# A change to a kernel

A Trainium2 kernel in Tile. Each change is traced through the code before it is run; then its result is given, and at the end why.

## The inputs

From the reference program:

~~~python
D_MODEL = 2048
BATCH = 1
SEQ = 512
DEPTH = 2
GRID_W = 64
EPS = 1e-6
A_HEADS = 8
A_DK = 128
A_DV = 128
A_CHUNK = 64
CONV_W = 5
B_HEADS = 8
B_KV_HEADS = 2
B_HD = 128
Q_BLOCK = 128
ROPE_THETA = 10000.0
C_WIDTH = 2048
C_GROUPS = 16
C_CHUNK = 128
A_W = A_HEADS * A_DK
B_W = B_HEADS * B_HD
B_KV_W = B_KV_HEADS * B_HD
IN0_SIZES = (A_W, A_W, A_HEADS * A_DV, A_HEADS * A_DV, 4 * A_HEADS, B_W, B_KV_W, B_KV_W, B_W)
kernel_name = "hybrid_deltanet_gqa_gmlp_encoder"
_drawn_inputs = setup_inputs
def setup_inputs(seed: int = 0) -> dict:
    key = jax.random.key(seed)
    ks = jax.random.split(key, 20)
    ne = (DEPTH + 1) // 2
    no = DEPTH // 2
    f32 = jnp.float32
    def nrm(k, shape, scale):
        return jax.random.normal(k, shape, f32) * scale
    in0 = sum(IN0_SIZES)
    x = nrm(ks[0], (BATCH, SEQ, D_MODEL), 1.0)
    norm0_g = 1.0 + nrm(ks[1], (ne, D_MODEL), 0.02)
    w_in0 = nrm(ks[2], (ne, D_MODEL, in0), D_MODEL ** -0.5)
    conv0_w = nrm(ks[3], (ne, CONV_W, 3 * A_W), CONV_W ** -0.5)
    a_log0 = jnp.log(jax.random.uniform(ks[4], (ne, 2, A_HEADS), f32, 1.0, 16.0))
    dt = jnp.exp(jax.random.uniform(ks[5], (ne, 2, A_HEADS), f32, math.log(1e-3), math.log(1e-1)))
    dt_bias0 = dt + jnp.log(-jnp.expm1(-dt))
    a_onorm_g0 = 1.0 + nrm(ks[6], (ne, A_DV), 0.02)
    b_qnorm_g0 = 1.0 + nrm(ks[7], (ne, B_HD), 0.02)
    b_knorm_g0 = 1.0 + nrm(ks[8], (ne, B_HD), 0.02)
    w_out0 = nrm(ks[9], (ne, A_HEADS * A_DV + B_W, D_MODEL), (A_HEADS * A_DV + B_W) ** -0.5)
    norm1_g = 1.0 + nrm(ks[10], (no, D_MODEL), 0.02)
    w_in1 = nrm(ks[11], (no, D_MODEL, 3 * C_WIDTH), D_MODEL ** -0.5)
    c_ln_g1 = 1.0 + nrm(ks[12], (no, C_WIDTH), 0.02)
    c_ln_b1 = nrm(ks[13], (no, C_WIDTH), 0.02)
    c_ws1 = nrm(ks[14], (no, C_GROUPS, C_CHUNK, C_CHUNK), C_CHUNK ** -0.5)
    c_bs1 = 1.0 + nrm(ks[15], (no, C_GROUPS, C_CHUNK), 0.01)
    w_out1 = nrm(ks[16], (no, C_WIDTH, D_MODEL), C_WIDTH ** -0.5)
    return {"x": x, "norm0_g": norm0_g, "w_in0": w_in0, "conv0_w": conv0_w, "a_log0": a_log0,
            "dt_bias0": dt_bias0, "a_onorm_g0": a_onorm_g0, "b_qnorm_g0": b_qnorm_g0,
            "b_knorm_g0": b_knorm_g0, "w_out0": w_out0, "norm1_g": norm1_g, "w_in1": w_in1,
            "c_ln_g1": c_ln_g1, "c_ln_b1": c_ln_b1, "c_ws1": c_ws1, "c_bs1": c_bs1, "w_out1": w_out1}
def setup_inputs(seed=0):
    import zlib
    import numpy as np
    out = dict(_drawn_inputs(seed))
    spreads = {}
    factors = {'norm0_g': 3.696,
     'a_onorm_g0': 5.965,
     'b_qnorm_g0': 8.0,
     'b_knorm_g0': 8.0,
     'norm1_g': 3.789,
     'c_ln_g1': 8.0,
     'c_ln_b1': 8.0,
     'c_bs1': 8.0}
    for name, (base, spread) in spreads.items():
        noise = np.random.default_rng([zlib.crc32(name.encode()), seed]).standard_normal(out[name].shape)
        drawn = base * np.exp(spread * noise) if base else spread * noise
        out[name] = jnp.asarray(drawn.astype(out[name].dtype))
    for name, factor in factors.items():
        out[name] = (out[name] * factor).astype(out[name].dtype)
    return out
~~~

## The kernel

This version passes the check below. Parts that the changes do not touch are left out, as marked.

~~~python
from contextlib import ExitStack
import concourse.bass as bass
import concourse.tile as tile
from concourse import mybir
from concourse.masks import make_identity
from concourse._compat import with_exitstack
F32 = mybir.dt.float32
F32R = mybir.dt.float32r
AF = mybir.ActivationFunctionType
ALU = mybir.AluOpType
AX = mybir.AxisListType
P = 128
D = 2048
T = 512
NT = T // P
KT = D // P
H = 8
C = 64
NC = T // C
EPS = 1e-6
RSQ = 128.0 ** -0.5
@with_exitstack
def encoder(ctx: ExitStack, tc: tile.TileContext, x, norm0_g, w_in0, conv0_w, a_log0, dt_bias0,
# ... lines 24 to 28 left out
    wi0, wo0, wi1, wo1 = w_in0[0], w_out0[0], w_in1[0], w_out1[0]
    sb = ctx.enter_context(tc.tile_pool(name="sb", bufs=1))
    ps = ctx.enter_context(tc.tile_pool(name="ps", bufs=1, space=bass.MemoryType.PSUM))
    dr = ctx.enter_context(tc.tile_pool(name="dr", bufs=1, space=bass.MemoryType.DRAM))
    n_ = [0]
    def uid(s):
        n_[0] += 1
        return f"{s}_{n_[0]}"
    def big(s, shape, dt=F32):
        return sb.tile(shape, dt, tag="big", bufs=8, name=uid(s))
    def m4(s, shape, dt=F32):
        return sb.tile(shape, dt, tag="m4", bufs=6, name=uid(s))
    def st(s, shape, dt=F32):
        return sb.tile(shape, dt, tag="st", bufs=12, name=uid(s))
    def tiny(s, shape):
        return sb.tile(shape, F32, tag="tiny", bufs=8, name=uid(s))
    def acc(s="acc"):
        return ps.tile([P, 512], F32, tag="acc", bufs=4, name=uid(s))
    def aux(s="aux"):
        return ps.tile([P, 512], F32, tag="aux", bufs=2, name=uid(s))
    def chain(s="chain"):
        return ps.tile([P, 512], F32, tag="chain", bufs=2, name=uid(s))
    def cst(s, shape, dt=F32):
        return sb.tile(shape, dt, tag=s, bufs=1, name=s)
    mm = nc.tensor.matmul
    ident = cst("ident", [P, P])
    make_identity(nc, ident)
    nhalf = cst("nhalf", [P, 16])
    nc.gpsimd.memset(nhalf, -0.5)
    ones = cst("ones", [P, P])
    nc.gpsimd.memset(ones, 1.0)
    def rsqrt(o, i):
        nc.gpsimd.tensor_tensor(o, i, nhalf[: i.shape[0], : i.shape[1]], op=ALU.pow)
    def transpose(o, i, k=P):
        nc.tensor.transpose(out=o, in_=i, identity=ident[:k, :k])
    al_d = dr.tile([3, 16, T], F32, name="al_d")
    kv_d = dr.tile([T, 2, 1024], F32, name="kv_d")
    g1_d = dr.tile([2, H, 4, C, C], F32, name="g1_d")
    g2_d = dr.tile([2, H, 4, C, C], F32, name="g2_d")
    u_d = dr.tile([P, 2, C * C], F32, name="u_d")
    e_d = dr.tile([3, P, 1024], F32, name="e_d")
    o_d = dr.tile([2, T, 1024], F32, name="o_d")
    ag_d = dr.tile([T, 1024], F32, name="ag_d")
    bg_d = dr.tile([H, P, T], F32, name="bg_d")
    bq_d = dr.tile([T, 1024], F32, name="bq_d")
# ... lines 74 to 79 stand in the diff
        def add(self, gen, par=False, first=False):
            self.todo.insert(0 if first else len(self.todo), [gen, 0, par])
        def active(self):
            n = 1
            while n < min(self.width, len(self.todo)) and self.todo[n][2] and self.todo[n - 1][2]:
                n += 1
            return self.todo[:n]
        def busy(self):
            return any(z[1] <= 1 for z in self.active())
        def run(self, budget, w=1.0):
            for z in self.active():
                z[1] -= w
            self.credit = min(self.credit + budget, 1.0)
            while self.credit > 0:
                z = next((z for z in self.active() if z[1] < 0.35), None)
                if z is None:
                    self.credit = min(self.credit, 0.0)
                    return
                try:
                    c = next(z[0])
                except StopIteration:
                    self.todo.remove(z)
                    continue
                if c < 0:
                    z[1] = -c
                else:
                    self.credit -= c
        def drain(self):
            while self.todo:
                self.run(1.0)
# ... lines 110 to 116 stand in the diff
    def stored(key, wait=4):
        pend.append([wait, None, key, None])
    def tick(w=1.0):
        for z in pend:
            z[0] -= w
        while pend and pend[0][0] < 0.35:
            _, dst, src, eng = pend.pop(0)
            if dst is None:
                done.add(src)
            else:
                eng.dma_start(dst, src)
    def sub(w, dve):
        dve *= w
        tick(w)
        if front.busy() and back.busy():
            f = 0.75 if ("scan", 1) in done else 0.35 if len(front.todo) <= 4 else 0.45 if "W" in done else 0.55
            front.run(f * dve, w)
            back.run((1.0 - f) * dve, w)
        else:
# ... lines 136 to 141 stand in the diff
    group("A2", wi0, 3776, 352)
    for nm, c0 in (("K0", 1024), ("K1", 1536), ("Q0", 0), ("Q1", 512)):
        group(nm, wi0, c0, 512, True)
    cols_of = {"V0": (2048, 512, True), "V1": (2560, 512, True), "A0": (3072, 352, False), "A1": (3424, 352, False),
               "BQ0": (4128, 512, False), "BQ1": (4640, 512, False), "BKV": (5152, 512, False)}
    ORD = "V0 BQ0 V1 BQ1 BKV A0 A1".split()
    for nm in ORD:
        group(nm, wi0, *cols_of[nm])
    for nm, c0 in (("BG0", 5664), ("BG1", 6176)):
# ... lines 151 to 195 stand in the diff
        def part(i, b):
            last = i == i0 + KT - 1
            if tail is None or b < 3:
                part_(i, b, banks[b], slice(0, n))
                if last:
                    evac(b, banks[b])
                return
            for c, bank in ((0, banks[3]), (256, half)):
                part_(i, b, bank, slice(c, c + 256))
                if last:
                    tail(b, bank[:, 0:256], c)
        def part_(i, b, bank, cs):
            hi, lo = splits[i]
            ah, al = act(i - i0)
            f, l = i == i0, i == i0 + KT - 1
            s = slice(b * P, (b + 1) * P)
            pt = bank[:, :cs.stop - cs.start]
            if tr:
                mm(pt, lhsT=hi[:, s], rhs=ah, start=f, stop=False)
                mm(pt, lhsT=hi[:, s], rhs=al, start=False, stop=False)
                mm(pt, lhsT=lo[:, s], rhs=ah, start=False, stop=l)
            else:
                mm(pt, lhsT=ah[:, s], rhs=hi[:, cs], start=f, stop=False)
                mm(pt, lhsT=ah[:, s], rhs=lo[:, cs], start=False, stop=False)
                mm(pt, lhsT=al[:, s], rhs=hi[:, cs], start=False, stop=l)
        tl = LOOK + 1 if tail is not None else 0
        for i in range(i0, i0 + KT - tl):
            for z in range(LOOK + 1 if i else 1):
                split(i + z)
            if late is not None and i == i0 + 10:
                late()
            if func is not None and i == i0 + 12:
                warm(func)
            for b in range(4):
                if first is not None and (b == 2 or i == 0 and b == 1):
                    next(first, None)
                part(i, b)
                sub(n / 512, rate)
            splits.pop(i)
        if tl:
            ks = range(i0 + KT - tl, i0 + KT)
            for i in ks:
                split(i)
            for b in range(4):
# ... lines 240 to 245 stand in the diff
    rows = st("rows", [P, P])
    cvr = st("cvr", [P, P])
    def load_x(c0, n):
        for i in range(2):
            nc.sync.dma_start(xts[i][:, :, c0:c0 + n],
                              x2[i * 256:(i + 1) * 256, c0:c0 + n].rearrange("(t p) c -> p t c", p=P))
    for qi in range(2):
        raws[qi] = sb.tile([P, 2, 512], F32, tag="raw", bufs=3, name=uid("raw"))
    def load_half(k):
        _, w, c0, n, _ = groups[0]
        nc.scalar.dma_start(raws[k // 2][:, k % 2, :n], w[k * P:(k + 1) * P, c0:c0 + n])
    nc.scalar.dma_start(rows[0:16], norm0_g[0].rearrange("(k p) -> k p", p=P))
# ... lines 258 to 260 left out
    warm(AF.Silu)
    load_x(512, 256)
    load_raw(2)
    load_x(768, 256)
    load_x(1024, 512)
    load_x(1536, 512)
    nc.gpsimd.dma_start(rows[16:32], norm1_g[0].rearrange("(k p) -> k p", p=P))
    nc.gpsimd.dma_start(rows[32:48], c_bs1[0])
    nc.gpsimd.dma_start(rows[48:49], a_onorm_g0[0:1, :])
    nc.gpsimd.dma_start(cvr[0:120], conv0_w[0].rearrange("j (b p) -> (j b) p", p=P))
    cols = cst("cols", [P, 33])
# ... lines 272 to 277 stand in the diff
        pt = chain("xk") if k % 2 else aux("xk")
        for t in range(NT):
            transpose(pt[:, t * P:(t + 1) * P], xts[t // 2][:, t % 2, k * P:(k + 1) * P])
        g = gcol[:, k:k + 1]
        hi = hT_h[k // 8][:, k % 8, :]
        nc.scalar.activation(hi, pt, AF.Copy, scale=g)
        nc.vector.scalar_tensor_tensor(hT_l[k // 8][:, k % 8, :], pt, g, hi.bitcast(F32), ALU.mult, ALU.subtract)
    def x_sq(q, t):
        jk = m4("jk", [P, 512])
        nc.scalar.activation(jk, xts[t // 2][:, t % 2, q * 512:(q + 1) * 512], AF.Square, accum_out=ssx[:, t, q:q + 1])
    def busy_pe(n):
        pt = aux("idle")
        for _ in range(n):
            mm(pt[:, 0:P], lhsT=ones, rhs=ones, start=True, stop=True)
    AHEAD = 2
    busy_pe(5)
    pc = chain("pc")
    transpose(pc[:, 0:16], rows[0:16, :], 16)
    nc.vector.tensor_copy(gcol, pc[:, 0:16])
    busy_pe(2)
    split(0)
    x_turn(0)
    busy_pe(4)
    def start():
        x_turn(1)
        split(1)
        yield
        x_sq(0, 0)
        for k in range(1, KT):
            if k + AHEAD - 1 < KT:
                x_turn(k + AHEAD - 1)
            x_sq(k // 4, k % 4)
            if k < KT - 1:
# ... lines 311 to 317 stand in the diff
        transpose(pcol[:, 128:248], cvr[0:120, :], 120)
        nc.vector.tensor_copy(cols, pcol[:, 16:49])
        nc.vector.tensor_copy(taps, pcol[:, 128:248])
        yield
    def norm_row():
        dg = st("dg0", [P, NT, P])
        for t in range(NT):
            nc.vector.tensor_scalar(dg[:, t, :], ident, rs0[:, t:t + 1], None, ALU.mult)
        yield -3
        pt = aux()
        for t in range(NT):
            mm(pt[:, t * P:(t + 1) * P], lhsT=ones, rhs=dg[:, t, :], start=True, stop=True)
        nc.scalar.copy(rs0B, pt)
        yield 0.5
    def act_in(hs, ls):
        def f(k):
            return hs[k // 8][:, k % 8, :], ls[k // 8][:, k % 8, :]
        return f
    act0 = act_in(hT_h, hT_l)
    al_ps = []
    def evac_ag(c0, n):
        def f(t, pt):
            na = min(n, 1024 - c0)
            s = st("ag", [P, 352])
            nc.scalar.activation(s[:, :na], pt[:, :na], AF.Silu, scale=rs0[:, t:t + 1])
            spill(ag_d[t * P:(t + 1) * P, c0:c0 + na], s[:, :na])
            if n > na:
                if not al_ps:
                    al_ps.append(st("al", [P, NT, 64]))
                    nc.gpsimd.memset(al_ps[0], 0.0)
                nc.vector.tensor_scalar(al_ps[0][:, t, :].rearrange("p (g z) -> p g z", g=2)[:, :, 0:16],
                                        pt[:, na:na + 32].rearrange("p (g z) -> p g z", g=2), rs0[:, t:t + 1], None,
                                        ALU.mult)
# ... lines 351 to 357 left out
        nc.scalar.activation(v, s, AF.Copy, scale=tp(2))
# ... lines 359 to 369 left out
    def sumsq(src, h, z):
        nc.scalar.activation(z.rearrange("p (c e i) -> p c e i", e=2, i=C), src, AF.Square)
        yield -3
        pt = aux("ssq")
        for t in range(NT):
            transpose(pt[:, t * P:(t + 1) * P], z[:, t * P:(t + 1) * P])
        nc.vector.tensor_reduce(sstat[:, h, :], pt.rearrange("p (t d) -> p t d", t=NT), AX.X, ALU.add)
        yield 0.6
    def spill_nat(src4, j, h):
        yield -3
        pt = aux()
        for t in range(NT):
            transpose(pt[:, t * P:(t + 1) * P], src4(t))
        s = st("nat", [P, NT, P])
        nc.scalar.copy(s, pt.rearrange("p (t d) -> p t d", t=NT))
        yield -5
        nc.sync.dma_start(kv_d[:, j, h * P:(h + 1) * P].rearrange("(t p) d -> p t d", p=P), s)
    def force(key):
        n = 0
        while key not in done:
            n += 1
            assert n < 3000, key
            tick()
# ... lines 393 to 398 stand in the diff
    def conv_gen(kind, g, b, s):
        h = g * 4 + b
        yield from conv_gen_(kind, g, b, s)
        done.add((kind, h))
    def conv_gen_(kind, g, b, s):
        h = g * 4 + b
        if kind == "v":
            yield from conv_silu("v", 16 + h, s, s)
            yield from spill_nat(lambda t: s[:, t * P:(t + 1) * P], 1, h)
            return
        kv = kqT[g][:, b].rearrange("p (c e) i -> p c e i", e=4)
        dst = kv[:, :, 1:3, :] if kind == "k" else kv[:, :, 0::3, :]
        yield from conv_silu(kind, (8 if kind == "k" else 0) + h, s, dst)
        if kind == "q":
            yield from sumsq(dst, h, s)
        else:
            flat = kqT[g][:, b].rearrange("p c i -> p (c i)")
            yield from spill_nat(lambda t: flat[:, t * 256 + 64:t * 256 + 192], 0, h)
    def evac_conv(kind, g):
        def f(b, pt):
            s = st("cs", [P, T])
            nc.vector.tensor_mul(s, pt, rs0B)
            front.add(conv_gen(kind, g, b, s), True)
        return f
    def evac_bg(g):
        def f(b, pt):
            s = st("bg", [P, T])
            nc.vector.tensor_mul(s, pt, rs0B)
            spill(bg_d[g * 4 + b], s)
# ... lines 428 to 435 left out
    def batch():
# ... lines 437 to 446 left out
        pt = aux()
        for t in range(NT):
            transpose(pt[0:64, t * P:(t + 1) * P], al_ps[0][:, t, :])
        al = st("alr", [64, T])
# ... lines 451 to 464 left out
        for d in range(2):
            for e in range(2):
                q = d * 64 + e * 32
                src = al_d[:, d * 8:d * 8 + 8, :].rearrange("j h (c f) -> j h c f", f=P)[:, :, :, e * C:(e + 1) * C]
# ... lines 469 to 471 left out
        gam, eg, egl, c1, c3 = (bsA[:, i, :] for i in range(8, 13))
        e_, r_, s_, s2, p_, sp = (bsB[:, i, :] for i in range(2, 8))
# ... lines 474 to 476 left out
        nc.scalar.activation(e_, e_, AF.Exp, scale=-1.0)
# ... lines 478 to 512 left out
        for z, (r0, k0) in enumerate(blks):
# ... lines 514 to 523 left out
        for dq, _, _ in dqs:
# ... lines 525 to 527 left out
        for z, (r0, k0) in enumerate(blks):
# ... lines 529 to 593 left out
        for i, (src, _, _) in enumerate(tabs):
# ... lines 595 to 598 left out
        pt = aux()
# ... lines 600 to 604 left out
        for dst, src in ((um[f, h0, h0], W[f, 2]), (um[f, h1, h1], M[f, 1]), (um[b, h0, h0], M[b, 0]),
                         (um[b, h1, h1], W[b, 1])):
            nc.gpsimd.dma_start(dst, src)
        for i, (_, dst, sw) in enumerate(tabs):
# ... lines 609 to 621 left out
        at = [((slice(k0, k0 + B), slice(r0, r0 + B)), (slice(r0, r0 + B), slice(k0, k0 + B))) for r0, k0 in blks]
# ... lines 623 to 649 left out
    def merge(d, eb, dst):
        yield -4
        for w in (1, 0, 2):
            src = e_d[w, d * 64:d * 64 + 64, :].rearrange("q x -> (q x)").rearrange("(g p i) -> p g i", p=P, i=32)
# ... lines 654 to 656 left out
        src = eb[1]
        for w in range(2):
# ... lines 659 to 668 left out
            src = z
# ... lines 670 to 696 left out
    def scan():
# ... lines 698 to 709 left out
        def load(it):
            if it >= len(steps):
                return
            g, s = steps[it]
            cf, cb, rf, rb = halves(s)
            ta = TA[it % 2]
            kv = m4("kv", [P, 2, 512])
            for d, c, r in ((0, cf, rf), (1, cb, rb)):
                for w in range(2):
                    nc.sync.dma_start(ta[r, w, :, r], uv[d, c % 2, c // 2, w][:, g * 4:g * 4 + 4, :])
                nc.sync.dma_start(kv[r], kv_d[c * C:(c + 1) * C, :, g * 512:(g + 1) * 512])
            slab[it] = (ta, kv, st("ob", [P, 4, P]))
        def s1(it, b):
# ... lines 723 to 729 left out
            R = wk[:, 0, :]
# ... lines 731 to 751 left out
        def s3(it, b, pt, wk):
# ... lines 753 to 818 left out
        def f(t, pt):
            z = st("bq", [P, 512])
            nc.scalar.activation(z, pt, AF.Copy, scale=rs0[:, t:t + 1])
            spill(bq_d[t * P:(t + 1) * P, g * 512:(g + 1) * 512], z)
        return f
    def evac_bkv(t, pt):
# ... lines 825 to 827 left out
        vh = kTV[0][:, 2, t * 256:(t + 1) * 256]
# ... lines 829 to 857 left out
    def rope(i):
        w, _ = heads[i]
        tb = att[0]
# ... lines 861 to 914 left out
    def attention():
        N = H * NT
# ... lines 917 to 949 left out
        def turn(i):
            m, t = divmod(i, 2)
            p, _ = items.pop(i)
            if t == 0:
                pts[m] = [m4("pT", [P, NT, 256], F32R) for _ in range(2)]
            pp = aux("at")
            for k in range(NT):
                transpose(pp[:, k * P:(k + 1) * P], p[:, k * P:(k + 1) * P])
            pv = pp.rearrange("p (k q) -> p k q", k=NT)
            hi = pts[m][0][:, :, t * P:(t + 1) * P]
# ... lines 960 to 980 left out
        at = {}
# ... lines 982 to 996 left out
    def yb_in():
# ... lines 998 to 1001 left out
        def load():
            nonlocal ready
            while ready < H and ("yb", ready) in done:
                nc.sync.dma_start(yo[:, ready, :], yb_d[ready])
                nc.sync.dma_start(sg[:, ready, :], bg_d[ready])
                ready += 1
# ... lines 1008 to 1026 left out
    def ya_out(g):
# ... lines 1028 to 1031 left out
        def load(t):
            if t < NT:
                ld[t] = [st(z, [P, 4, P]) for z in ("of", "ob2", "ag2")]
                for z, src in zip(ld[t], (o_d[0], o_d[1], ag_d)):
                    nc.sync.dma_start(z, src[t * P:(t + 1) * P, gs].rearrange("p (h d) -> p h d", h=4))
        load(0)
        yield -8
        for t in range(NT):
# ... lines 1040 to 1052 left out
            r2 = tiny("ro2", [P, 4])
            rsqrt(r2, r)
            yield -2
            nc.vector.tensor_tensor(ag, ag, r2.unsqueeze(2).to_broadcast([P, 4, P]), op=ALU.mult)
# ... lines 1057 to 1061 left out
            pv = pt.rearrange("p (a t) -> p a t", a=4)
            hi = yaT[g][:, 0, :, ts]
            nc.scalar.activation(hi, pv, AF.Copy, scale=cols[:, 32:33])
            yield -1
            nc.vector.scalar_tensor_tensor(yaT[g][:, 1, :, ts], pv, cols[:, 32:33], hi.bitcast(F32), ALU.mult, ALU.subtract)
            yield 0.6
        done.add(("ya", g))
    proj("A2", act0, evac_ag(704, 352), start())
    front.add(norm_row())
# ... lines 1071 to 1076 stand in the diff
    proj("Q1", act0, evac_conv("q", 1))
    front.add(gram_q(), True)
    evs = {"V0": evac_conv("v", 0), "V1": evac_conv("v", 1), "A0": evac_ag(0, 352), "A1": evac_ag(352, 352),
           "BQ0": evac_bq(0), "BQ1": evac_bq(1), "BKV": evac_bkv}
    for nm in ORD:
        if nm == "BKV":
            force(("T", 0))
            force(("T", 1))
            force("A2")
        proj(nm, act0, evs[nm])
        stored(nm)
        if nm == "BKV":
            front.add(keys(), True)
    proj("BG0", act0, evac_bg(0))
# ... lines 1091 to 1097 stand in the diff
            force(("ya", k // 4))
            return yaT[k // 4][:, 0, k % 4, :], yaT[k // 4][:, 1, k % 4, :]
        force(("ybT", k - 8))
# ... lines 1101 to 1107 stand in the diff
                nc.sync.dma_start(xr[t], x2[t * P:(t + 1) * P, js])
        def evac(t, pt):
# ... lines 1110 to 1280 stand in the diff
                spill(out2[t * P:(t + 1) * P, js], xr[t])
            else:
                nc.sync.dma_start(out2[t * P:(t + 1) * P, js], xr[t])
        def tail(t, pt, c):
            z = xr[t][:, c:c + 256]
# ... lines 1286 to 1292 stand in the diff
        "w_out0", "norm1_g", "w_in1", "c_ln_g1", "c_ln_b1", "c_ws1", "c_bs1", "w_out1"]
_OUTS = [((1, 512, 2048), "float32")]
def _rope_tables():
    import numpy as np
    t = np.arange(T)
    nf = P // 4
    inv = np.float32(10000.0) ** (-np.arange(nf, dtype=np.float32) / np.float32(nf))
# ... lines 1300 to 1304 left out
def kernel(**inputs):
# ... lines 1306 to 1308 left out
    from concourse import mybir as _mybir
    from concourse.bass_utils import run_bass_kernel_spmd as _run
# ... lines 1311 to 1313 left out
    for name, a in [(n, inputs[n]) for n in _INS] + [("cos_t", cos), ("sin_t", sin)]:
        a = _np.ascontiguousarray(a)
        arrays[f"in_{name}_dram"] = a
        args.append(nc.dram_tensor(f"in_{name}_dram", a.shape, _mybir.dt.from_np(a.dtype), kind="ExternalInput").ap())
    for i, (shape, dtype) in enumerate(_OUTS):
        dt = _mybir.dt.from_np(_np.dtype(dtype))
        args.append(nc.dram_tensor(f"out_{i}_dram", shape, dt, kind="ExternalOutput").ap())
# ... lines 1321 to 1326 left out
~~~

## The check

Each version is built for the chip and then run in the instruction-level simulator with its race detector on. The run must end, and the outputs must be finite and agree with the reference within bounds. A version can fail by a data race, a semaphore race, a deadlock, NaN or inf, wrong values, a read of memory that it has not written, or a refusal by the build. The simulator fills memory that was never written with NaN and refuses most reads of bytes that still belong to an earlier tile. Tile gives a tile its slot at its first write; tiles of one tag take their slots in the order in which the code first writes them, while other ready work may be reordered; a deadlock over slots is found when the kernel is built.

## Change 1, to the kernel above

~~~diff
--- before.py
+++ after.py
@@ -74,6 +74,11 @@
     bk_d = dr.tile([T, 256], F32, name="bk_d")
     yb_d = dr.tile([H, P, T], F32, name="yb_d")
     x1_d = dr.tile([T, D], F32, name="x1_d")
+    v_d = dr.tile([KT, P, NT, P], F32, name="v_d")
+    z_d = dr.tile([KT, P, T], F32, name="z_d")
+    HK = D // 2
+    tv_d = {q: dr.tile([HK, 1024], F32, name=f"tv{q}_d") for q in ("T1", "T2", "T3", "T4")}
+    tg_d = {q: dr.tile([HK, 2048], F32, name=f"tg{q}_d") for q in ("T1", "T2", "T3", "T4")}
     class Lane:
         def __init__(self, width):
             self.todo, self.credit, self.width = [], 0.0, width
@@ -110,7 +115,7 @@
     RATE = 0.42
     RATES = {'V0': 0.44, 'K1': 0.36, 'BG0': 0.44, 'BQ0': 0.46, 'A1': 0.4, 'Q1': 0.38, 'K0': 0.38}
     ST = [1, 4, 6, 9, 11, 14]
-    front, back, side = Lane(2), Lane(4), Lane(1)
+    front, back, side, mem = Lane(2), Lane(4), Lane(1), Lane(1)
     done, pend = set(), []
     def spill(dst, src, wait=4, eng=None):
         pend.append([wait, dst, src, eng or nc.sync])
@@ -136,6 +141,7 @@
             front.run(dve, w)
             back.run(dve, w)
         side.run(1.0, w)
+        mem.run(1.0, w)
     groups = []
     def group(name, w, c0, n, tr=False):
         groups.append((name, w, c0, n, tr))
@@ -151,45 +157,67 @@
         group(nm, wi0, c0, 512, True)
     for j in range(4):
         group(f"O{j}", wo0, j * 512, 512)
-    for j in range(4):
-        group(f"VV{j}", wi1, 2048 + j * 512, 512)
-    for j in range(4):
-        group(f"GG{j}", wi1, 4096 + j * 512, 512)
-        group(f"UU{j}", wi1, j * 512, 512)
+    FAST = ("P1", "P2", "P6", "N5", "P7", "Q4", "N3")
+    fasts = [("VV", j) for j in range(2)] + [("GU", j) for j in range(4)]
+    def quarters(kind, j):
+        c1, c2, t = (2048, 3072, tv_d) if kind == "VV" else (4096, 0, tg_d)
+        up, dn = slice(0, HK), slice(HK, D)
+        c = lambda c0: slice(c0 + j * 512, c0 + j * 512 + 512)
+        z = {q: t[q][:, j * 512:j * 512 + 512] for q in t}
+        z["B11"], z["B12"], z["B21"], z["B22"] = wi1[up, c(c1)], wi1[up, c(c2)], wi1[dn, c(c1)], wi1[dn, c(c2)]
+        return [z[q] for q in ("B11", "B21", "T2", "T1", "T3", "T4", "B22")]
+    slabs = [(g[1][q * 256:(q + 1) * 256, g[2]:g[2] + g[3]], g[3]) for g in groups for q in range(KT // 2)]
+    F0 = len(slabs)
+    slabs += [(z[q * 256:(q + 1) * 256, :], 512) for f in fasts for z in quarters(*f) for q in range(4)]
+    FR, F1 = F0 + 28, len(slabs)
     for j in range(4):
         group(f"R{j}", wo1, j * 512, 512)
-    slabs = [(gi, q) for gi in range(len(groups)) for q in range(KT // 2)]
+    slabs += [(g[1][q * 256:(q + 1) * 256, g[2]:g[2] + g[3]], g[3]) for g in groups[-4:] for q in range(KT // 2)]
     raws, splits = {}, {}
     LOOK = 2
+    ex_, wx_ = [], []
+    def ex(i):
+        if not ex_:
+            ex_.append(big("ex", [P, 8, 512]))
+        return ex_[0][:, i, :]
     def load_raw(qi):
         if qi >= len(slabs) or qi in raws:
             return
-        gi, q = slabs[qi]
-        _, w, c0, n, _ = groups[gi]
-        raw = sb.tile([P, 2, 512], F32, tag="raw", bufs=3, name=uid("raw"))
-        nc.sync.dma_start(raw[:, :, :n], w[q * 256:(q + 1) * 256, c0:c0 + n].rearrange("(a p) c -> p a c", p=P))
+        src, n = slabs[qi]
+        if FR <= qi < F1 and (qi - FR) % 4 == 3:
+            ex(0)
+            raw = ex_[0][:, 0:2, :]
+        else:
+            raw = sb.tile([P, 2, 512], F32, tag="raw", bufs=3, name=uid("raw"))
+        nc.sync.dma_start(raw[:, :, :n], src.rearrange("(a p) c -> p a c", p=P))
         raws[qi] = raw
     def split(i):
         if i >= 2 * len(slabs) or i in splits:
             return
         qi, a = divmod(i, 2)
-        n = groups[slabs[qi][0]][3]
+        n = slabs[qi][1]
         raw = raws[qi]
-        hi = sb.tile([P, 512], F32R, tag="whi", bufs=LOOK + 1, name=uid("whi"))
-        lo = sb.tile([P, 512], F32R, tag="wlo", bufs=LOOK + 1, name=uid("wlo"))
+        if F0 <= qi < F1 and (i - 2 * F0) % 4 == 3:
+            if not wx_:
+                wx_.extend(st("wx", [P, 512], F32R) for _ in range(2))
+            hi, lo = wx_
+        else:
+            hi = sb.tile([P, 512], F32R, tag="whi", bufs=LOOK + 1, name=uid("whi"))
+            lo = sb.tile([P, 512], F32R, tag="wlo", bufs=LOOK + 1, name=uid("wlo"))
         nc.scalar.copy(hi[:, :n], raw[:, a, :n])
         nc.vector.tensor_sub(lo[:, :n], raw[:, a, :n], hi[:, :n].bitcast(F32))
         splits[i] = (hi, lo)
         if a == 0:
             load_raw(qi + 2)
+            if FR + 3 <= qi + 3 < F1:
+                load_raw(qi + 3)
     pos = [0]
     wrm = cst("wrm", [P, 1])
     def warm(func):
         nc.scalar.activation(wrm, nhalf[:, 0:1], func)
     def proj(name, act, evac, first=None, late=None, func=None, tail=None):
         i0 = pos[0]
-        nm, _, _, n, tr = groups[i0 // KT]
-        assert nm == name, (nm, name)
+        _, _, _, n, tr = next(g for g in groups if g[0] == name)
         banks = [acc() for _ in range(4)]
         half = chain() if tail is not None else None
         rate = RATES.get(name, RATE) if i0 < 14 * KT else 0.45
@@ -240,6 +268,65 @@
                 for i in ks:
                     part(i, b)
         pos[0] = i0 + KT
+    def fast(f, ops, evac, late=None, warms={}):
+        i0 = pos[0]
+        assert i0 == 2 * F0 + 56 * fasts.index(f)
+        home, todo = {}, []
+        for i in range(i0, i0 + 56):
+            o, k = FAST[(i - i0) // 8], (i - i0) % 8
+            for z in range(LOOK + 2):
+                if z < LOOK + 1 or i + z >= 2 * F0 + 3 and i + z < 2 * F1:
+                    split(i + z)
+            if k == 4 and o in warms:
+                warm(warms[o])
+            if k == 0 and o == "N3" and late is not None:
+                late()
+            if k == 0:
+                home[o] = [(chain if o[0] == "N" else acc)() for _ in range(2)]
+            hi, lo = splits[i]
+            a = ops(o, k)
+            for tb in range(2):
+                pt = home[o][tb]
+                ah, al = (a[:, w, tb * P:(tb + 1) * P] for w in range(2))
+                mm(pt, lhsT=ah, rhs=hi, start=k == 0, stop=False)
+                mm(pt, lhsT=ah, rhs=lo, start=False, stop=False)
+                mm(pt, lhsT=al, rhs=hi, start=False, stop=k == 7)
+                if tb == 0 and todo:
+                    evac(*todo.pop(0))
+                sub(1.0, 0.27)
+            splits.pop(i)
+            if k == 7:
+                todo.append((o, home[o]))
+        for z in todo:
+            evac(*z)
+        pos[0] = i0 + 56
+    def sums():
+        rows = [(t, n, c1, c2, q) for t, n, c1, c2 in ((tv_d, 1024, 2048, 3072), (tg_d, 2048, 4096, 0)) for q in range(8)]
+        def move(i, o, src, add):
+            t, n, c1, c2, q = rows[i]
+            rs = slice(q * P, (q + 1) * P)
+            if src in t:
+                s_ = t[src][rs, :]
+            else:
+                r0 = q * P + (HK if src[1] == "2" else 0)
+                c0 = c2 if src[2] == "2" else c1
+                s_ = wi1[r0:r0 + P, c0:c0 + n]
+            if add:
+                nc.gpsimd.dma_start(t[o][rs, :], s_, accum_op=ALU.add)
+            else:
+                nc.gpsimd.dma_start(t[o][rs, :], s_)
+            return n / 1024.0
+        STEPS = ((("T3", "B12", 0), ("T1", "B11", 0)), (("T3", "B22", 1), ("T1", "B12", 1)), (("T2", "T3", 0),),
+                 (("T2", "B11", 1),), (("T4", "T2", 0),), (("T4", "B21", 1),))
+        for n in range(len(rows) + len(STEPS) - 1):
+            if n == SUMS_STOP:
+                yield from until("A2")
+            for d, todo in enumerate(STEPS):
+                if 0 <= n - d < len(rows):
+                    for z in todo:
+                        yield -5.0 * move(n - d, *z)
+        done.add("sums")
+    SUMS_STOP = 8
     hT_h = [big("hTh", [P, 8, T], F32R) for _ in range(2)]
     hT_l = [big("hTl", [P, 8, T], F32R) for _ in range(2)]
     xts = [big("xt", [P, 2, D]) for _ in range(2)]
@@ -272,6 +359,8 @@
     taps = cst("taps", [P, 120])
     gcol = cst("gcol", [P, 16])
     ssx = cst("ssx", [P, NT, 4])
+    sc1 = cst("sc1", [P, NT])
+    ep1 = cst("ep1", [P, NT])
     rs0 = cst("rs0", [P, NT])
     rs0B = cst("rs0B", [P, T])
     def x_turn(k):
@@ -311,7 +400,11 @@
                 yield
         nc.vector.tensor_reduce(rs0, ssx, AX.X, ALU.add)
         nc.vector.tensor_scalar(rs0, rs0, 1.0 / D, EPS, ALU.mult, ALU.add)
+        nc.vector.tensor_scalar(sc1, rs0, 1.0 - EPS, None, ALU.add)
         rsqrt(rs0, rs0)
+        rsqrt(sc1, sc1)
+        nc.vector.tensor_tensor(ep1, sc1, sc1, op=ALU.mult)
+        nc.vector.tensor_scalar(ep1, ep1, EPS, None, ALU.mult)
         yield
         pcol = aux()
         transpose(pcol[:, 0:49], rows[0:49, :], 49)
@@ -393,6 +486,7 @@
             front.run(1.0)
             back.run(1.0)
             side.run(1.0)
+            mem.run(1.0)
     def until(*keys):
         while not all(k in done for k in keys):
             yield -1
@@ -1071,6 +1165,7 @@
     for g in range(2):
         kqT[g] = big("kqT", [P, 4, 16, C])
     back.add(batch(), True)
+    mem.add(sums())
     proj("K0", act0, evac_conv("k", 0))
     proj("K1", act0, evac_conv("k", 1))
     proj("Q0", act0, evac_conv("q", 0))
@@ -1091,7 +1186,6 @@
     proj("BG1", act0, evac_bg(1))
     stored("BG")
     front.add(yb_in())
-    h1_h, h1_l = [], []
     ss1 = cst("ss1", [P, NT, 4])
     def act_y(k):
         if k < 8:
@@ -1101,7 +1195,7 @@
         return ybT[0][:, k - 8, :], ybT[1][:, k - 8, :]
     def out0_group(j):
         js = slice(j * 512, (j + 1) * 512)
-        xr = []
+        xr, xs = [], []
         def load():
             for t in range(NT):
                 xr.append(st("xr", [P, 512]))
@@ -1110,171 +1204,314 @@
             z = xr[t]
             nc.vector.tensor_add(z, pt, z)
             spill(x1_d[t * P:(t + 1) * P, js], z)
+            xs.append(st("xs", [P, 512]))
+            nc.scalar.activation(xs[t], z, AF.Copy, scale=sc1[:, t:t + 1])
             jk = st("jk", [P, 512])
-            nc.scalar.activation(jk, z, AF.Square, accum_out=ss1[:, t, j:j + 1])
+            nc.scalar.activation(jk, xs[t], AF.Square, accum_out=ss1[:, t, j:j + 1])
         proj(f"O{j}", act_y, evac, late=load)
-        front.add(h1_turn(j, xr))
-    def h1_turn(j, xr):
+        front.add(h1_turn(j, xs))
+    opd = {}
+    def op(nm, p):
+        if nm not in opd:
+            opd[nm] = big("op" + nm, [P, 8, 2, 256], F32R)
+        return opd[nm][:, p]
+    def halves2(nm, p, src):
+        z = op(nm, p)
+        nc.scalar.copy(z[:, 0], src)
+        nc.vector.tensor_sub(z[:, 1], src, z[:, 0].bitcast(F32))
+    hup, hdn = [], {}
+    def h1_turn(j, xs):
         yield -2
+        if not hup:
+            hup.append(big("hup", [P, 8, T]))
         for a in range(4):
             k = j * 4 + a
-            if k % 8 == 0:
-                h1_h.append(big("h1h", [P, 8, T], F32R))
-                h1_l.append(big("h1l", [P, 8, T], F32R))
             pt = aux()
             for t in range(NT):
-                transpose(pt[:, t * P:(t + 1) * P], xr[t][:, a * P:(a + 1) * P])
-            hi = h1_h[k // 8][:, k % 8, :]
-            g1 = cols[:, k:k + 1]
-            nc.scalar.activation(hi, pt, AF.Copy, scale=g1)
-            nc.vector.scalar_tensor_tensor(h1_l[k // 8][:, k % 8, :], pt, g1, hi.bitcast(F32), ALU.mult, ALU.subtract)
-            yield 0.6
+                transpose(pt[:, t * P:(t + 1) * P], xs[t][:, a * P:(a + 1) * P])
+            if j < 2:
+                h = hup[0][:, k, :]
+            else:
+                if a % 2 == 0:
+                    hdn[k - 8] = m4("hdn", [P, 2, T])
+                h = hdn[k - 8 - a % 2][:, a % 2, :]
+            nc.scalar.activation(h, pt, AF.Copy, scale=cols[:, k:k + 1])
+            yield -1
+            if j < 2:
+                halves2("A11", k, h[:, 0:256])
+                yield 0.5
+                s = st("s3", [P, 256])
+                nc.vector.tensor_sub(s, h[:, 0:256], h[:, 256:512])
+                halves2("S3", k, s)
+                done.add(("A11", k))
+                done.add(("S3", k))
+                yield 0.9
+            else:
+                halves2("A12", k - 8, h[:, 0:256])
+                done.add(("A12", k - 8))
+                yield 0.5
+        if j == 3:
+            yield from until("O3")
+            yield from mixes()
+    def mixes():
+        def both(p):
+            h = hdn[p - p % 2][:, p % 2, :]
+            return hup[0][:, p, 0:256], hup[0][:, p, 256:512], h[:, 0:256], h[:, 256:512]
+        def mix(p, n):
+            a11, a21, a12, a22 = both(p)
+            s = m4("mix", [P, 4, 256])
+            nc.vector.tensor_sub(s[:, 0], a21, a22)
+            nc.vector.tensor_sub(s[:, 1], s[:, 0], a11)
+            return s
+        for p in range(8):
+            s = mix(p, 2)
+            yield 0.8
+            halves2("S2", p, s[:, 1])
+            done.add(("S2", p))
+            yield 0.5
+        for p in range(8):
+            s = mix(p, 3)
+            yield 0.8
+            halves2("Sa", p, s[:, 0])
+            done.add(("Sa", p))
+            yield 0.5
+        for p in range(8):
+            halves2("A22", p, both(p)[3])
+            done.add(("A22", p))
+            yield 0.5
+        for p in range(8):
+            s = mix(p, 3)
+            nc.vector.tensor_add(s[:, 2], both(p)[2], s[:, 1])
+            yield 1.2
+            halves2("S4", p, s[:, 2])
+            done.add(("S4", p))
+            yield 0.5
     for j in range(4):
         out0_group(j)
+    done.add("O3")
     rs1 = cst("rs1", [P, NT])
     sm = tiny("sm", [P, NT])
     nc.vector.tensor_reduce(sm, ss1, AX.X, ALU.add)
-    nc.vector.tensor_scalar(sm, sm, 1.0 / D, EPS, ALU.mult, ALU.add)
+    nc.vector.scalar_tensor_tensor(sm, sm, 1.0 / D, ep1, ALU.mult, ALU.add)
     rsqrt(rs1, sm)
-    act1 = act_in(h1_h, h1_l)
+    USES = {"P1": "A11", "P2": "A12", "P6": "S2", "N5": "Sa", "P7": "S3", "Q4": "A22", "N3": "S4"}
+    def act1(o, p):
+        force((USES[o], p))
+        return op(USES[o], p)
     bst = sb.tile([P, 120], F32, tag="taps", bufs=1, name="bst")[:, 0:96].rearrange("p (t j s) -> p t j s", t=NT, j=4)
-    vt = []
-    def evac_v1(j):
-        def f(t, pt):
-            if not vt:
-                vt.extend(big("vt", [P, 2, D]) for _ in range(2))
-            z = vt[t // 2][:, t % 2, j * 512:(j + 1) * 512]
-            nc.scalar.activation(z, pt, AF.Gelu, scale=rs1[:, t:t + 1])
-            front.add(stats(z, t, j))
+    v_ready = [0]
+    mv = cst("mv1", [P, 4, NT])
+    def combine(take):
+        t = {}
+        def into(nm, banks, other=None, f=ALU.add):
+            new = t[other] if other == "U2" else [st("pp", [P, 512]) for _ in range(2)]
+            for tb in range(2):
+                if other is None:
+                    nc.scalar.copy(new[tb], banks[tb])
+                else:
+                    nc.vector.tensor_tensor(new[tb], banks[tb], t[other][tb], op=f)
+            t[nm] = new
+        def out(c, banks, nm, f):
+            for tb in range(2):
+                take(c, tb, banks[tb], t[nm][tb], f)
+        def f(o, banks):
+            if o == "P1":
+                into("X", banks)
+            elif o == "P2":
+                out("11", banks, "X", ALU.add)
+            elif o == "P6":
+                into("U2", banks, "X")
+            elif o == "N5":
+                t["N5"] = banks
+                t["Y"] = [st("pp", [P, 512]) for _ in range(2)]
+                for tb in range(2):
+                    nc.vector.tensor_tensor(t["Y"][tb], banks[tb], t["U2"][tb], op=ALU.subtract)
+            elif o == "P7":
+                into("U3", banks, "U2")
+                out("22", t["N5"], "U3", ALU.subtract)
+            elif o == "Q4":
+                out("21", banks, "U3", ALU.add)
+            else:
+                out("12", banks, "Y", ALU.add)
         return f
+    def take_v(j):
+        def take(c, tb, pt, y, f):
+            z = st("v1", [P, 512])
+            nc.vector.tensor_tensor(z, pt, y, op=f)
+            t = tb + 2 * (c[0] == "2")
+            g = j + 2 * (c[1] == "2")
+            nc.scalar.activation(z, z, AF.Gelu, scale=rs1[:, t:t + 1])
+            front.add(stats(z, t, g))
+            spill(v_d[g * 4:g * 4 + 4, :, t, :].rearrange("g p c -> p g c"), z.rearrange("p (g c) -> p g c", g=4))
+        return take
     def stats(z, t, j):
         nc.vector.bn_stats(bst[:, t, j, :], z)
+        v_ready[0] += 1
         yield 0.6
-    for j in range(4):
-        proj(f"VV{j}", act1, evac_v1(j), func=AF.Gelu if j == 0 else None)
+    nb = cst("nb1", [P, NT])
     def layer_norm1():
-        lg = [[m4("lg", [P, 1024]) for _ in range(2)] for _ in range(2)]
-        for i, src in enumerate((c_ln_g1, c_ln_b1)):
-            for hf in range(2):
-                nc.gpsimd.dma_start(lg[i][hf], src[0:1, hf * 1024:(hf + 1) * 1024].to_broadcast([P, 1024]))
+        while v_ready[0] < 16:
+            yield -1
         for t in range(NT):
-            mv = tiny("mv", [P, 4])
-            nc.vector.bn_aggr(mv[:, 0:2], bst[:, t].rearrange("p a b -> p (a b)"))
-            nc.vector.tensor_scalar(mv[:, 2:3], mv[:, 1:2], EPS, None, ALU.add)
-            rsqrt(mv[:, 3:4], mv[:, 2:3])
-            yield 1.0
-            for hf in range(2):
-                z = vt[t // 2][:, t % 2, hf * 1024:(hf + 1) * 1024]
-                nc.vector.tensor_scalar(z, z, mv[:, 0:1], mv[:, 3:4], ALU.subtract, ALU.mult)
-                yield 0.6
-                nc.vector.tensor_mul(z, z, lg[0][hf])
-                yield 1.1
-                nc.vector.tensor_add(z, z, lg[1][hf])
-                yield 1.1
+            nc.vector.bn_aggr(mv[:, 0:2, t], bst[:, t].rearrange("p a b -> p (a b)"))
+        nc.vector.tensor_scalar(mv[:, 2, :], mv[:, 1, :], EPS, None, ALU.add)
+        rsqrt(mv[:, 3, :], mv[:, 2, :])
+        done.add("ln")
+        yield 1.0
+    def take_gu(sgs, us):
+        def take(c, tb, pt, y, f):
+            dst = us if c[1] == "2" else sgs
+            h = c[0] == "2"
+            if h not in dst:
+                dst[h] = m4("gu", [P, 2, 512])
+            z = dst[h][:, tb, :]
+            nc.vector.tensor_tensor(z, pt, y, op=f)
+            t = tb + 2 * h
+            nc.scalar.activation(z, z, AF.Gelu if c[1] == "2" else AF.Silu, scale=rs1[:, t:t + 1])
+        return take
+    for j in range(2):
+        fast(("VV", j), act1, combine(take_v(j)), warms={"P1": AF.Gelu} if j == 0 else {})
+    stored("v1")
     front.add(layer_norm1())
-    zT = [None, None]
-    def gate_evac(sgs):
-        def f(t, pt):
-            if t % 2 == 0:
-                sgs.append(m4("sg1", [P, 2, 512]))
-            nc.scalar.activation(sgs[t // 2][:, t % 2, :], pt, AF.Silu, scale=rs1[:, t:t + 1])
-        return f
-    def u_evac(us):
-        def f(t, pt):
-            if t % 2 == 0:
-                us.append(m4("u1", [P, 2, 512]))
-            nc.scalar.activation(us[t // 2][:, t % 2, :], pt, AF.Gelu, scale=rs1[:, t:t + 1])
-        return f
+    z_h, z_l, zs = [], [], {}
+    def z_home(k):
+        if k in zs:
+            return zs[k]
+        if k < 2:
+            if 0 not in zs:
+                z = [m4("z01", [P, 2, T], F32R) for _ in range(2)]
+                zs[0], zs[1] = ((y[:, 0, :], y[:, 1, :]) for y in z)
+        else:
+            i, j = divmod(k - 2, 8)
+            while len(z_h) <= i:
+                z_h.append(big("zh", [P, 8, T], F32R))
+                z_l.append(big("zl", [P, 8, T], F32R))
+            zs[k] = z_h[i][:, j, :], z_l[i][:, j, :]
+        return zs[k]
+    def z_split(k, src):
+        hi, lo = z_home(k)
+        nc.scalar.copy(hi, src)
+        nc.vector.tensor_sub(lo, src, hi.bitcast(F32))
+        done.add(("zs", k))
     def spatial(j, us, sgs):
-        ws = st("ws", [P, 4, P])
-        nc.gpsimd.dma_start(ws, c_ws1[0, j * 4:(j + 1) * 4].rearrange("g t s -> t g s"))
+        yield from until("v1", "ln")
+        g4 = lambda z: z.rearrange("p (a t) -> p a t", a=4)
+        lg = [st("lg", [P, 512]) for _ in range(2)]
+        for z, src in zip(lg, (c_ln_g1, c_ln_b1)):
+            nc.gpsimd.dma_start(z, src[0:1, j * 512:(j + 1) * 512].to_broadcast([P, 512]))
+        ws = g4(ex(4))
+        nc.sync.dma_start(ws, c_ws1[0, j * 4:(j + 1) * 4].rearrange("g t s -> t g s"))
+        def v_load(a):
+            z = g4(ex(5 + a % 2))
+            nc.sync.dma_start(z, v_d[j * 4 + a])
+            return z
+        def v_norm(a):
+            for n in range(NT):
+                nc.vector.tensor_scalar(vr[:, n, :], vr[:, n, :], mv[:, 0, n:n + 1], mv[:, 3, n:n + 1],
+                                        ALU.subtract, ALU.mult)
+            yield 0.9
+            for z, f in zip(lg, (ALU.mult, ALU.add)):
+                nc.vector.tensor_tensor(vr, vr, z[:, a * P:(a + 1) * P].unsqueeze(1).to_broadcast([P, NT, P]), op=f)
+                yield 0.7
+        def v_split():
+            vh, vl = st("vh", [P, 512], F32R), st("vl", [P, 512], F32R)
+            nc.scalar.copy(g4(vh), vr)
+            nc.vector.tensor_sub(g4(vl), vr, g4(vh).bitcast(F32))
+            return vh, vl
+        vr = v_load(0)
         for i in range(2):
             nc.vector.tensor_mul(us[i], us[i], sgs[i])
             yield 1.1
-        yield 1.0
+        yield -4
         pw = aux("pw")
         for a in range(4):
             transpose(pw[:, a * P:(a + 1) * P], ws[:, a, :])
-        wh = st("wh", [P, 4, P], F32R)
-        wl = st("wl", [P, 4, P], F32R)
-        pv = pw.rearrange("p (a t) -> p a t", a=4)
-        nc.scalar.copy(wh, pv)
-        nc.vector.tensor_sub(wl, pv, wh.bitcast(F32))
+        wh = st("wh", [P, 512], F32R)
+        wl = st("wl", [P, 512], F32R)
+        nc.scalar.copy(wh, pw)
+        nc.vector.tensor_sub(wl, pw, wh.bitcast(F32))
+        wh, wl = g4(wh), g4(wl)
         yield 0.6
-        vhl = {}
-        def v_split(a):
-            g = j * 4 + a
-            cs = slice(g * P, (g + 1) * P)
-            vh = st("vh", [P, NT, P], F32R)
-            vl = st("vl", [P, NT, P], F32R)
-            for i in range(2):
-                nc.scalar.copy(vh[:, 2 * i:2 * i + 2, :], vt[i][:, :, cs])
-                nc.vector.tensor_sub(vl[:, 2 * i:2 * i + 2, :], vt[i][:, :, cs],
-                                     vh[:, 2 * i:2 * i + 2, :].bitcast(F32))
-            vhl[a] = (vh.rearrange("p n c -> p (n c)"), vl.rearrange("p n c -> p (n c)"))
         def z_out(a):
             g = j * 4 + a
-            if g % 8 == 0:
-                zT[g // 8] = big("zT", [P, 8, T])
             pz = aux("pz")
             for t in range(NT):
                 transpose(pz[:, t * P:(t + 1) * P], us[t // 2][:, t % 2, a * P:(a + 1) * P])
-            nc.scalar.copy(zT[g // 8][:, g % 8, :], pz)
-        v_split(0)
+            if j == 3:
+                z_split(g, pz)
+            else:
+                zo = ex(7)
+                nc.scalar.copy(zo, pz)
+                spill(z_d[g], zo, 2)
+                stored(("z", g), 2)
+        yield from v_norm(0)
+        nxt = v_split()
+        vr = v_load(1)
         yield 0.7
         yield -2
         for a in range(4):
             g = j * 4 + a
-            vh2, vl2 = vhl.pop(a)
+            vh2, vl2 = nxt
             sp = aux("sp")
             mm(sp, lhsT=wh[:, a, :], rhs=vh2, start=True, stop=False)
             mm(sp, lhsT=wh[:, a, :], rhs=vl2, start=False, stop=False)
             mm(sp, lhsT=wl[:, a, :], rhs=vh2, start=False, stop=True)
+            if a < 3:
+                yield from v_norm(a + 1)
             for i in range(2):
                 z = us[i][:, :, a * P:(a + 1) * P]
                 nc.vector.scalar_tensor_tensor(z, sp[:, i * 256:(i + 1) * 256].rearrange("p (n c) -> p n c", n=2),
                                                cols[:, 16 + g:17 + g], z, ALU.add, ALU.mult)
+            yield 1.0
             if a < 3:
-                v_split(a + 1)
-            yield 1.3
+                nxt = v_split()
+                if a < 2:
+                    vr = v_load(a + 2)
+            yield 0.7
+            yield -2
             z_out(a)
             yield 0.1
-        done.add(("z", j))
-    z_h, z_l, zs = [], [], {}
-    def z_split(k):
-        if k < 2:
-            z = m4("z01", [P, 2, T], F32R)
-            zs[k] = z[:, 0, :], z[:, 1, :]
-        else:
-            i, j = divmod(k - 2, 8)
-            if j == 0:
-                z_h.append(big("zh", [P, 8, T], F32R))
-                z_l.append(big("zl", [P, 8, T], F32R))
-            zs[k] = z_h[i][:, j, :], z_l[i][:, j, :]
-        hi, lo = zs[k]
-        src = zT[k // 8][:, k % 8, :]
-        nc.scalar.copy(hi, src)
-        nc.vector.tensor_sub(lo, src, hi.bitcast(F32))
-        done.add(("zs", k))
+            yield -2
+    zld = {}
+    def z_load(k):
+        if k < 12 and k not in zld:
+            zld[k] = st("zl", [P, T])
+            nc.sync.dma_start(zld[k], z_d[k])
+    def z_first():
+        for k in range(2):
+            force(("z", k))
+            z_load(k)
+    def z_firsts():
+        for k in range(2):
+            z_split(k, zld.pop(k))
     def z_splits():
-        for k in range(2, KT):
-            yield from until(("z", k // 4))
-            z_split(k)
+        z_load(2)
+        z_load(3)
+        for k in range(2, 12):
+            yield from until(("z", k))
+            z_load(k)
+            z_split(k, zld.pop(k))
+            if k + 2 < 12:
+                yield from until(("z", k + 2))
+                z_load(k + 2)
             yield 0.6
     for j in range(4):
-        sgs, us = [], []
-        proj(f"GG{j}", act1, gate_evac(sgs), func=AF.Silu)
-        proj(f"UU{j}", act1, u_evac(us), func=AF.Gelu, late=(lambda: (z_split(0), z_split(1))) if j == 3 else None)
+        sgs, us = {}, {}
+        fast(("GU", j), act1, combine(take_gu(sgs, us)), late=z_first if j == 3 else None,
+             warms={"P2": AF.Silu, "P7": AF.Gelu, "Q4": AF.Silu, "N3": AF.Gelu})
         front.add(spatial(j, us, sgs))
+    z_firsts()
     back.add(z_splits())
     def actz(k):
         force(("zs", k))
         return zs[k]
     def out_group(j):
         js = slice(j * 512, (j + 1) * 512)
-        xr = [st("xo", [P, 512]) for _ in range(NT)]
-        for t in range(NT):
-            nc.sync.dma_start(xr[t], x1_d[t * P:(t + 1) * P, js])
+        xr = []
+        def load():
+            for t in range(NT):
+                xr.append(st("xo", [P, 512]))
+                nc.sync.dma_start(xr[t], x1_d[t * P:(t + 1) * P, js])
         def evac(t, pt):
             nc.vector.tensor_add(xr[t], pt, xr[t])
             if j < 3:
@@ -1286,7 +1523,7 @@
             nc.vector.tensor_add(z, pt, z)
             eng = nc.scalar if c else nc.sync
             eng.dma_start(out2[t * P:(t + 1) * P, j * 512 + c:j * 512 + c + 256], z)
-        proj(f"R{j}", actz, evac, tail=tail if j == 3 else None)
+        proj(f"R{j}", actz, evac, late=load, tail=tail if j == 3 else None)
     for j in range(4):
         out_group(j)
 _INS = ["x", "norm0_g", "w_in0", "conv0_w", "a_log0", "dt_bias0", "a_onorm_g0", "b_qnorm_g0", "b_knorm_g0",
~~~

### Trace

1. Hunks in order.
- DRAM tiles `v_d`, `z_d`, four `tv_d` [1024,1024] and four `tg_d` [1024,2048] are added.
- Lane `mem` is added; `sub` and `force` run it.
- The VV, GG and UU groups become `quarters` slabs. `load_raw` and `split` gain extra homes, `ex` (tag big) and `wx` (tag st).
- `fast` does seven products on acc and chain banks. `sums` builds T1 to T4 by accumulating DMAs.
- `sc1` and `ep1` prescale the second norm.
- `h1_turn` and `mixes` build seven `op` tiles.
- `combine`, `take_v`, `take_gu`, `layer_norm1`, `spatial` and the z path are rewritten. `out_group` loads late.

2. Is the seven-product algebra right? The code gives S2=a21-a22-a11, Sa=a21-a22, S3=a11-a21, S4=a12+S2. `STEPS` gives T3=B12+B22, T1=B11+B12, T2=T3+B11, T4=T2+B21.
- C22 = N5-(P7+P6+P1). The a21 terms are (b11+b12)+(b12+b22)-(b11+b12+b22)=b12; a22 gives b22; a11 gives 0.
- C21 = Q4+U3. a11 gives 0, a21 gives b11, a22 gives b21.
- C12 = N3+N5-P6-P1. a12 gives b22, a11 gives b12, a21 and a22 cancel.
- C11 = P1+P2.
All four are correct. U3 overwrites U2 in place, but Y was formed one evacuation earlier, at N5.

3. Do the slabs match the products? `quarters` returns B11,B21,T2,T1,T3,T4,B22 against `FAST` P1,P2,P6,N5,P7,Q4,N3 with `USES` A11,A12,S2,Sa,S3,A22,S4, so they match. In `move`, "B21" takes row HK+q*128 and column c1; "B12" takes the upper rows and c2. Eighteen groups give F0=144, and F1=144+168=312. After six `fast` calls `pos` is 288+336=624=2*F1, where R0 starts.

4. Is every T row written, in code order, before `load_raw` reads it? Nothing forces "sums", so the ticks must be counted.
- A move costs 5 ticks for tv and 10 for tg.
- Before `SUMS_STOP`, n=0..7 make 16+14+6+5+4+3=48 moves, 240 ticks. K0,K1,Q0,Q1 alone supply 256.
- "A2" is forced before BKV, at 8*64=512 ticks at the latest. The rest is 16*5+64*10=720 ticks.
- The tv moves end with n=12. Rounds n=8..12 cost 50+60+65+70+75=320, so they end by about 832. VV0 starts at 512+64+88+128+256=1048.
- The tg moves end by about 1232, plus a few ticks lost to w=0.6875 rounding. GU0 starts at 1048+224=1272 and its T2 slab is requested about 14 ticks later.
The margin is about 50 ticks, and each `force` adds ticks to `mem` as well. The tables precede their reads.

5. Can two accumulates on the same bytes collide? The T3 copy is at n, its accumulate at n+1, and the T2 copy from T3 at n+2. The DMA page of the Trainium skill says that an accumulate must wait for the earlier DMA's semaphore. All of these name slices of the `t[o]` tiles, so the dependency tracker sees RAW and WAW. The queue is `nc.gpsimd`, the one that may accumulate. The dtype is F32 throughout and a row has at most 2048 elements.

6. Split slots: `fast` keeps i..i+3 live. `(i - 2 * F0) % 4 == 3` takes `wx`, so three remain for the three whi/wlo slots. `wx` for local 7 is written at i=4, after the matmuls of 3. At i=2*F1-2, z=2 splits 2*F1, and z=3 is cut by `< 2 * F1`. Raw slabs: from FR, four are live and one of each four is `ex`; the last fast slab, offset 139, is 3 mod 4. Both close.

7. PSUM. acc is taken by P1,P2,P6,P7,Q4, two each of four slots. P1 is evacuated in P2's k=0, before P6 asks. chain: the N5 banks are read for Y at P7's k=0 and for C22 at Q4's k=0, and N3 then takes them. `start=k == 0` stands only on the first matmul into each whole-bank tile, so no group shares a bank.

8. Tag big, 8 slots of 16 KiB. During O: two yaT, two ybT, hup, A11, S3, A12 make eight. After `until("O3")`, S2, Sa, A22 and S4 take the four freed. Then `ex` is the ninth. Its first DMA comes from split(2*FR), at VV0 local i=53 (N3, k=5), while S4 has perhaps only been built up to p=4 or 5. Does this deadlock? hup's remaining readers are vector subs into `mix` (m4: four hdn plus two slots); the copies out of `mix` go into the S4 tile that already holds its slot. None needs `ex` or the sync queue. They proceed, hup goes free, and `ex` gets the slot. The wait resolves.

9. Tag st, 12 slots. Stats wait behind `mixes` in `front`. At N3 k=0 of VV0: wx 2, U3 2, Y 2, v1 for C11, C22, C21 6, total 12. C12's two tiles then replace U3. At GU with spatial: wx 2, pp 4, lg 2, wh/wl 2, vh/vl 2, again 12; the next vh/vl follow the matmuls that read the old pair. GU3's two `zl` can wait, and the Q4 evacuation, emitted right after, frees U3 and needs only an m4 tile. In R0: xo 4, zl 2, lg 2, wh 2, vh 2 is 12. Exactly full, but no cycle appears.

10. Tag m4, 6 slots: spatial(j) holds two us after the products, and GU(j+1) takes four. Spatial(j) costs about 20 of budget plus 22 ticks of waits, near 96 ticks at 0.27, against 112 per GU, so it ends before GU(j+2) asks.

11. `ex(7)` is rewritten by each `z_out` with j < 3 while `spill(z_d[g], zo, 2)` is delayed. Could the DMA be emitted after the next copy? Between two `z_out` calls stand two `yield -2` and 4.1 of budget, hence more than four ticks; the spill leaves after two. `stored(("z", g), 2)` follows it in FIFO order, so z reads come later. `z_load(2)` and `z_load(3)` have no `until`, but they belong to spatial(0), long finished after GU3. "v1" is stored after the v spills in the same way.

12. Indices: `g = j + 2 * (c[1] == "2")` gives v column 512*g, and `v_d[g*4..]` carries token p, tile t, channel c. `vr` alternates ex(5) and ex(6), reloaded after each split. `us[False]` and `us[True]` are us[0] and us[1]. `z_home` hands each of k=0,1 one tile's two halves.

13. Norm: xs=x1*sc1 and `ep1`=EPS*sc1², so xs*rs1 equals x1 over its rms. `sc1` and `ep1` are written in `start` before use. The cst growth is under two hundred bytes per partition; the full total includes tiles in unseen lines. `nb1` is never read.

14. Weighing: no fault stands. The riskiest access is the unforced read of `tg_d`, closed by the tick count in step 4 and `force("A2")` before BKV. What remains is exactly full st slots and the accumulating DRAM DMAs. The forecast is a pass.

Verdict before the run: it passes the check (chance of passing: 75 in 100).

### Result

The version passed the check. It also gave the right result on a Trainium2 chip.

## Why change 1 passed

A near version deadlocked:

~~~text
DeadlockException: Deadlock detected!
Tile opS4_1722_10094 (needed by I-10095, InstTensorCopy from kernel.py::1220) is waiting for a slot of tag 'big' of pool 'sb' (bufs=8); all of that tag's slots are held by ex_1588_9422, hup_1411_8417, opA11_1413_8427, opA12_1544_9155, opA22_1701_9965, opS2_1630_9609, opS3_1417_8439, opSa_1676_9846.
Tile raw_1731_10129 (needed by I-10130, InstDMACopy from kernel.py::192) is waiting for a slot of tag 'raw' of pool 'sb' (bufs=3); all of that tag's slots are held by raw_1709_10017, raw_1717_10068, raw_1725_10101.
If the tiles on a line above must be live at the same time, raise bufs= for their tag or give some of them another tag.
[cut]
~~~

From that version to this one (the hunks that bear on the fault; 5 others are left out):

~~~diff
--- before.py
+++ after.py
@@ -170,5 +170,5 @@
     F0 = len(slabs)
     slabs += [(z[q * 256:(q + 1) * 256, :], 512) for f in fasts for z in quarters(*f) for q in range(4)]
-    F1 = len(slabs)
+    FR, F1 = F0 + 28, len(slabs)
     for j in range(4):
         group(f"R{j}", wo1, j * 512, 512)
@@ -185,5 +185,5 @@
             return
         src, n = slabs[qi]
-        if F0 <= qi < F1 and (qi - F0) % 4 == 3:
+        if FR <= qi < F1 and (qi - FR) % 4 == 3:
             ex(0)
             raw = ex_[0][:, 0:2, :]
@@ -210,5 +210,5 @@
         if a == 0:
             load_raw(qi + 2)
-            if F0 + 3 <= qi + 3 < F1:
+            if FR + 3 <= qi + 3 < F1:
                 load_raw(qi + 3)
     pos = [0]
~~~

The tightest place is tag `big` with its 8 slots. The seven `op` tiles (A11, A12, S2, Sa, S3, A22, S4) are reused by every `fast` call. `hup` must live until `mixes` has built S4. That makes eight, and `ex` is a ninth.

The near version used `(qi - F0) % 4 == 3`, so slab F0+3 went into `ex`. It was requested from `load_raw(qi + 3)` when slab F0 was first split, in O3's look-ahead, before `mixes` began. Its message lists `ex`, `hup`, A11, A12, A22, S2, S3 and Sa as holders while `opS4` waits. S4 needs a slot, `hup` cannot end before S4 is built, and the six operands and `ex` have later uses. The waiting `raw` tile is likely a consequence.

`FR = F0 + 28` with `FR <= qi < F1` moves the first `ex` write to slab FR+3. It is requested at VV0 local i=53 (N3, k=5). `force((USES[o], p))` for N3, p=0, at i=48 has already made S4 take its slot. `ex` then waits only for `hup`, whose remaining readers need neither `ex` nor the sync queue. The order of first writes is the checker's stated slot rule; the slot counts are in the code.

The trace in hindsight. The forecast was right. Step 8 decided it: it found `ex` as the ninth `big` tile, placed its first DMA at i=53, and showed that `hup` can still end.

Step 11 is false in "two `yield -2` and 4.1 of budget" for each gap. Between a=2 and a=3 `v_norm` is skipped, so the budget is 0.1+1.0+0.7=1.8. The two waits still outlast the spill's wait of 2, so its conclusion holds.

Step 4's counts recompute: 240, 320, 720, 1232 and 1272. The pass agrees with its unforced `tg_d` margin, and with the exactly full `st` tag of step 9. Step 13 left the SBUF total open because tiles stand in left-out lines; the build settles that.

To carry over. When a change lets a look-ahead load take a slot of a full tag, find its first write in code order and check that every tile of that tag needed to release a slot has already had its own first write.
